# A change to a kernel

A Trainium2 kernel in Tile for eight cores. Each change is traced through the code before it is run; then its result is given, and at the end why.

## The inputs

From the reference program:

~~~python
D_MODEL = 1024
BATCH = 1
SEQ = 512
DEPTH = 2
GRID_W = 64
CTX_LEN = 256
N_MIXERS = 2
FF_HIDDEN = 2816
RW_HEAD = 64
RW_HEADS = D_MODEL // RW_HEAD
DECAY_LORA = 64
AAA_LORA = 64
GATE_LORA = 160
HY_N_FILT = 2
HY_BANDS = 16
HY_EMB = 2 * HY_BANDS + 1
HY_HID = 64
HY_FAST_DECAY = 0.3
HY_SLOW_DECAY = 1.5
HY_TARGET = 1e-2
NORM_EPS = 1e-6
GN_EPS = 64e-5
N_RWKV = (DEPTH + N_MIXERS - 1) // N_MIXERS
N_HYENA = DEPTH // N_MIXERS
kernel_name = 'hybrid_rwkv7_hyena_diffusion_block'
F32 = jnp.float32
_first_inputs = setup_float32
~~~

The reference program's inputs, by name, type and shape, before any split over the cores:

~~~text
x: bfloat16 [1, 512, 1024]
c: bfloat16 [1, 1024]
ctx: bfloat16 [1, 256, 1024]
c_ctx: bfloat16 [1024]
mod_w: bfloat16 [2, 1024, 9216]
mod_b: bfloat16 [2, 9216]
norm_g: bfloat16 [2, 3, 1024]
ffn_w_gu: bfloat16 [2, 2, 1024, 5632]
ffn_w_down: bfloat16 [2, 2, 2816, 1024]
rw_mix: bfloat16 [1, 6, 1024]
rw_w_rkv: bfloat16 [1, 3, 1024, 1024]
rw_w_o: bfloat16 [1, 1024, 1024]
rw_w0: bfloat16 [1, 2, 1024]
rw_w1: bfloat16 [1, 2, 1024, 64]
rw_w2: bfloat16 [1, 2, 64, 1024]
rw_a0: bfloat16 [1, 2, 1024]
rw_a1: bfloat16 [1, 2, 1024, 64]
rw_a2: bfloat16 [1, 2, 64, 1024]
rw_g1: bfloat16 [1, 1024, 160]
rw_g2: bfloat16 [1, 160, 1024]
rw_k_k: bfloat16 [1, 1024]
rw_k_a: bfloat16 [1, 1024]
rw_r_k: bfloat16 [1, 16, 64]
rw_ln_g: bfloat16 [1, 1024]
rw_ln_b: bfloat16 [1, 1024]
hy_w_in: bfloat16 [1, 1024, 3072]
hy_conv_w: bfloat16 [1, 3, 3072]
hy_conv_b: bfloat16 [1, 3072]
hy_f_w1: bfloat16 [1, 33, 64]
hy_f_b1: bfloat16 [1, 64]
hy_f_freq: bfloat16 [1, 2, 64]
hy_f_w2: bfloat16 [1, 64, 64]
hy_f_b2: bfloat16 [1, 64]
hy_f_w3: bfloat16 [1, 64, 2048]
hy_deltas: bfloat16 [1, 2, 1024]
hy_bias: bfloat16 [1, 2, 1024]
hy_w_out: bfloat16 [1, 1024, 1024]
final_g: bfloat16 [1024]
~~~

## The kernel

This version passes the check below. Parts that the changes do not touch are left out, as marked.

~~~python
import math
from contextlib import ExitStack
import ml_dtypes
import numpy as np
import concourse.bass as bass
from concourse import mybir
BF = mybir.dt.bfloat16
F16 = mybir.dt.float16
F32 = mybir.dt.float32
ALU = mybir.AluOpType
ACT = mybir.ActivationFunctionType
AX = mybir.AxisListType
# ... lines 13 to 17 left out
LEVELS = (2, 4, 8, 16, 32)
def input_shard_spec():
    last3 = (None, None, A8)
    return {
        "x": last3,
        "ctx": last3,
        "ffn_w_down": (None, None, A8, None),
        "final_g": (A8,),
        "rw_w_rkv": (None, None, None, A8),
        "rw_w_o": last3,
# ... lines 28 to 31 left out
        "rw_g2": last3,
# ... lines 33 to 37 left out
        "hy_deltas": last3,
        "hy_bias": last3,
        "hy_w_out": last3,
    }
def _constants():
# ... lines 43 to 53 left out
    for n in range(2):
# ... lines 55 to 57 left out
        cols.append(("maskM%d" % n, np.concatenate([lt, le64, lt, le64, low], 1)))
# ... lines 59 to 61 left out
    cols.append(("m1", np.concatenate([m1, m1], 1)))
    cols.append(("eye2", np.concatenate([eye, eye], 1)))
    for n in range(2):
        for s in LEVELS:
            colset = [q for q in range(128) if ((q % 64) // s) % 2 == n]
            m = np.zeros((128, 64), np.float32)
            for j, q in enumerate(colset):
                m[:, j] = ((hd == q // 64) & (tok // (2 * s) == (q % 64) // (2 * s))
                           & ((tok // s) % 2 == 1 - n))
            cols.append(("maskT%d_%d" % (n, s), m))
    rst = np.ones((128, 512), np.float32)
    rst[:, ::64] = 0.0
    cols.append(("rst", rst))
    off, o = {}, 0
    for k, v in cols:
        off[k] = (o, v.shape[1])
        o += v.shape[1]
    cb = np.concatenate([np.asarray(v, np.float32) for _, v in cols], 1).astype(ml_dtypes.bfloat16)
# ... lines 80 to 92 left out
    return (cb, off, cf, np.ascontiguousarray(fwd).astype(np.float16),
            np.ascontiguousarray(inv).astype(np.float16), eye.astype(np.float16))
def kernel(tc, ins, outs):
# ... lines 96 to 99 left out
    d_cb = nc.inline_tensor(cb_np, name="c_bf")
    d_cf = nc.inline_tensor(cf_np, name="c_f32")
    d_fwd = nc.inline_tensor(fwd_np, name="c_fwd")
    d_inv = nc.inline_tensor(inv_np, name="c_inv")
# ... lines 104 to 113 left out
    wk = wctx.enter_context(tc.sbuf_pool(name="wk", bufs=1))
    wk2 = wctx.enter_context(tc.sbuf_pool(name="wk2", bufs=2))
    def bank(name, shape=(128, 512), dt=F32):
        return ps.tile(list(shape), dt, name=name, tag="b")
    pid = nc.sync.partition_id()
# ... lines 119 to 121 left out
    cb = cons.tile([128, cb_np.shape[1]], BF, name="cb")
    cf = cons.tile([128, 132], F32, name="cf")
    eh = cons.tile([128, 128], F16, name="eh")
    def C(k):
        o, n = coff[k]
        return cb[:, o:o + n]
# ... lines 128 to 135 left out
    nc.scalar.dma_start(out=cb[:, 0:194], in_=d_cb[:, 0:194])
    nc.scalar.dma_start(out=pk[0:8, :], in_=ins["c"].rearrange("o (r c) -> (o r) c", c=128))
    nc.scalar.dma_start(out=pk[8:16, :], in_=ins["c_ctx"].rearrange("(r c) -> r c", c=128))
    own = bass.ds(pid * 128, 128)
    nc.sync.dma_start(out=pk[16:34, :],
                      in_=ins["mod_b"][:, :].rearrange("l (i q) -> (l i) q", q=1024)[:, own])
    nc.sync.dma_start(out=pk[34:40, :], in_=ins["norm_g"][:, :, :].rearrange("l i c -> (l i) c")[:, own])
    mw = {}
# ... lines 144 to 149 stand in the diff
            touch(mw[(l, i)][0:1, 0, 0:1], after)
            nc.sync.dma_start(
                out=mw[(l, i)][:],
                in_=ins["mod_w"][l, :, bass.ds(i * 1024 + pid * 128, 128)].rearrange("(k p) c -> p k c", p=128))
    load_mod(0, 0, 2)
    nc.scalar.dma_start(out=cf[:], in_=d_cf[:, 0:132])
    def load_vectors():
# ... lines 157 to 165 left out
        nc.sync.dma_start(out=pk2[50:59, :], in_=ins["hy_conv_w"][0].rearrange("j (i q) -> (j i) q", q=1024)[:, own])
        nc.sync.dma_start(out=pk2[59:62, :], in_=ins["hy_conv_b"][0].rearrange("(i q) -> i q", q=1024)[:, own])
        nc.sync.dma_start(out=pk2[112:118, :], in_=ins["rw_mix"][0][:, own])
    ffn_w = {}
    wts2 = None
    def load_ffn(l, i, part=None, after=None):
        if part in (None, 0):
            pool = wts2 if (l, i) == (1, 0) else wts
            gu = pool.tile([128, 8, 2, 352], BF, name="gu%d%d" % (l, i), tag="gu", bufs=1)
            dn = pool.tile([128, 3, 1024], BF, name="dn%d%d" % (l, i), tag="dn", bufs=1)
            ffn_w[(l, i)] = (gu, dn)
        gu, dn = ffn_w[(l, i)]
        for h in range(2):
            if part in (None, h):
                touch(gu[0:1, 0, h, 0:1], after)
                nc.sync.dma_start(
# ... lines 182 to 190 stand in the diff
    def ring(shape, dt, name):
        return comm.tile(shape, dt, name=name, tag="rx", bufs=5)
    def vcol(i):
        return vec[:, i:i + 1] if i < 40 else vec[:, 128 + i:129 + i]
    def allgather(out_ap, in_ap, pattern):
        with tc.collective(replica_groups=GROUPS, shared_outs=[out_ap], sems=1) as cc:
# ... lines 197 to 206 left out
    def rpow(dst, src_ap, n, mul, add, op1=ALU.add):
        tmp = small.tile([128, 16], F32, name="rp", tag="rp")
        if op1 == ALU.add:
            v.tensor_scalar(tmp[:, 0:n], src_ap, float(mul), float(add), ALU.mult, ALU.add)
        else:
            v.tensor_scalar(tmp[:, 0:n], src_ap, float(add), None, ALU.max)
        g.tensor_tensor(dst, tmp[:, 0:n], mh[:, 0:n], ALU.pow)
# ... lines 214 to 238 stand in the diff
        t_.transpose(xp[:, j * 128:(j + 1) * 128], xt[:, j, :], ident)
    v.tensor_copy(x[:], xp[:, 0:768])
    def stat(xcols, n, dst, nm, split=False):
        sq = small.tile([128, 512], BF, name="sq" + nm, tag="sq", bufs=2)
        s.activation(sq[:, 0:n], xcols, ACT.Square)
        pb = bank("ss" + nm)
        for j in range(n // 128):
            t_.matmul(pb[:, j:j + 1], sq[:, j * 128:(j + 1) * 128], C("ones")[:, 0:1], start=True, stop=True)
        if split:
            m = n // 128
            v.tensor_copy(dst[:, 0:m], pb[:, 0:m])
            v.tensor_tensor(dst[:, m:2 * m], pb[:, 0:m], dst[:, 0:m], ALU.subtract)
        else:
            v.tensor_copy(dst, pb[:, 0:n // 128])
# ... lines 253 to 285 left out
    def compute_mod(l, i0, i1):
        pb = bank("mod%d%d" % (l, i0))
        for i in range(i0, i1):
            for k in range(8):
                t_.matmul(pb[:, i * 4:i * 4 + 4], mw[(l, i)][:, k, :], sc[:, k, :], start=(k == 0), stop=(k == 7))
        hl = small.tile([128, 9, 2], F32, name="mhl%d%d" % (l, i0), tag="mhl")
        pv = pb[:, 0:36].rearrange("p (i w) -> p i w", w=4)
        v.tensor_tensor(hl[:, i0:i1, :], pv[:, i0:i1, 0:2],
                        vec[:, 16 + 9 * l + i0:16 + 9 * l + i1].unsqueeze(2).to_broadcast([128, i1 - i0, 2]), ALU.add)
        v.tensor_tensor(mod[l][:, i0:i1, :], hl[:, i0:i1, :], pv[:, i0:i1, 2:4], ALU.add)
# ... lines 296 to 299 left out
    def Acol(l, i, w):
        return Avec[:, l * 3 + i, w:w + 1]
    def mcol(l, i, w):
        return mod[l][:, i, w:w + 1]
    gate = cons.tile([128, 16], F32, name="gate")
    rs0 = gather_stat([(x[:, 512:768], 256), (x[:, 0:512], 512)], "s0")
    compute_mod(0, 0, 2)
    compute_A(0, 0)
    load_ffn(0, 0, 1, after=rs0[0:1, 0:1])
# ... lines 309 to 312 left out
    SEG = {"c": (512, 256, 1), "l0": (0, 256, 0), "l1": (256, 256, 0)}
    rsb_c = rs_bank(rs0, 0, 256, "c")
    rsb_l = rs_bank(rs0, 2, 512, "l")
    h0 = {}
    for seg in ("c", "l0", "l1"):
        o, n, w = SEG[seg]
        hs = comm.tile([128, 256], F16, name="h0s" + seg, tag="h0s", bufs=2)
        src = rsb_c if seg == "c" else rsb_l[:, o:o + 256]
        make_h(hs[:], x[:, o:o + n], src, n, Acol(0, 0, w), mcol(0, 0, w), seg)
        hr = ring([128, 8, 256], F16, "h0r" + seg)
# ... lines 323 to 336 stand in the diff
    def mod_d(i0, i1):
        compute_mod(1, i0, i1)
    def mod_e():
        for i in range(3):
            compute_A(1, i)
        v.tensor_scalar(gate[:, 6:8], mod[1][:, 2, :], 0.5, None, ALU.mult)
        v.tensor_scalar(gate[:, 8:10], mod[1][:, 5, :], 1.0, None, ALU.mult)
        v.tensor_scalar(gate[:, 10:12], mod[1][:, 8, :], 0.5, None, ALU.mult)
    MT = ((0, 128), (128, 128), (256, 96))
    def ffn_tail(hid, dn, n, dt, seg, nm, gcol):
        o = SEG[seg][0]
        snd = comm.tile([128, 8, 256], dt, name="as" + nm, tag="as", bufs=2)
        for d in range(8):
            pd = bank("pd" + nm)
            for m, (m0, mn) in enumerate(MT):
                t_.matmul(pd[:, 0:n], dn[0:mn, m, d * 128:(d + 1) * 128], hid[0:mn, m, 0:n],
# ... lines 353 to 357 left out
            if d % 3 == 2:
                yield
        rcv = ring([128, 8, 256], dt, "ar" + nm)
        alltoall(rcv[:], snd[:])
        yield
        pr = bank("pr" + nm)
        idt = eh[:] if dt == F16 else ident
# ... lines 365 to 370 stand in the diff
        gu, dn = ffn_w[(0, 0)]
        hr = h0[seg]
        hid = ffnp.tile([128, 3, 256], F16, name="hid0" + seg, tag="hid")
        for m, (m0, mn) in enumerate(MT):
            pg, pu = bank("pg" + seg), bank("pu" + seg)
            for k in range(8):
                t_.matmul(pg[0:mn, 0:n], gu[:, k, 0, m0:m0 + mn], hr[:, k, :], start=(k == 0), stop=(k == 7))
            for k in range(8):
                t_.matmul(pu[0:mn, 0:n], gu[:, k, 1, m0:m0 + mn], hr[:, k, :], start=(k == 0), stop=(k == 7))
            sg = ffnp.tile([128, 256], F32, name="sg0" + seg, tag="sg0")
            s.activation(sg[0:mn, :], pg[0:mn, 0:n], ACT.Silu)
            v.scalar_tensor_tensor(hid[0:mn, m, :], sg[0:mn, :], 1.0 / 16, pu[0:mn, 0:n], ALU.mult, ALU.mult)
            hids[(seg, m)] = hid[0:1, m, 0:1]
            yield
        w = SEG[seg][2]
        if seg == "c":
            mod_b()
        yield from ffn_tail(hid, dn, n, F16, seg, "0" + seg, gate[:, w:w + 1])
    wrkv = rwp.tile([128, 3, 8, 128], BF, name="wrkv")
    wl = rwp.tile([128, 8, 2, 2, 64], BF, name="wl")
    wg1 = rwp.tile([128, 8, 160], BF, name="wg1")
    w2p = rwp.tile([128, 2, 2, 128], BF, name="w2p")
    wg2 = rwp.tile([128, 2, 128], BF, name="wg2")
    wo = rwp.tile([128, 8, 128], BF, name="wo")
# ... lines 395 to 424 stand in the diff
        t_.transpose(vp2[:, 0:128], pk2[:], ident)
        v.tensor_copy(vec[:, 128:256], vp2[:, 0:128])
        w = vec[:, 128:256]
        v.tensor_scalar(dcol[:, 0:2], w[:, 41:43], 0.5, None, ALU.mult)
        v.tensor_scalar(dcol[:, 2:4], w[:, 43:45], 0.5, None, ALU.mult)
        v.tensor_scalar(dcol[:, 4:5], w[:, 46:47], 0.5, None, ALU.mult)
# ... lines 431 to 433 left out
    def shift_mix(seg_o, n, rsb, w, which, nm):
# ... lines 435 to 437 left out
        v.tensor_scalar(h[:, 0:n], t1[:, 0:n], Acol(0, 1, w), mcol(0, 3, w), ALU.mult, ALU.add)
        return h
    def shifted(h, n, lat, nm):
        sh = wk2.tile([128, 512], F32, name="sh" + nm, tag="sh", bufs=1)
        if lat:
# ... lines 443 to 458 left out
    def mix_gather(h, sh, n, which, nm):
        xs = comm.tile([128, 512], F16, name="xs" + nm + which, tag="xs", bufs=2)
        v.scalar_tensor_tensor(xs[:, 0:n], sh[:, 0:n], vcol(112 + MIX[which]), h[:, 0:n], ALU.mult, ALU.add)
        xr = comm.tile([128, 8, 512], F16, name="xr" + nm + which, tag="xr", bufs=2)
# ... lines 463 to 473 left out
    def time_mix(lat):
        n = 512 if lat else 256
        nt = n // 128
        nch = n // 64
        nm = "L" if lat else "C"
        o = 0 if lat else 512
        w = 0 if lat else 1
# ... lines 481 to 483 left out
        sh = shifted(h, n, lat, nm)
        R = {}
        ALIAS = {"la": "lw", "et": "hh", "et2": "sh", "ksq": "e1", "th": "tg", "hs0": "kf", "hs1": "nb"}
        T = lambda name, dt=F16: wk2.tile([128, 512], dt, name=name + nm, tag=ALIAS.get(name, name), bufs=1)
        xr = mix_gather(h, sh, n, "w", nm)
        pb = proj(lambda k: wl[:, k, 0, :, :].rearrange("p d r -> p (d r)"), xr, n, "w" + nm)
# ... lines 490 to 492 left out
        for d in range(2):
            pb = bank("w2" + nm)
            t_.matmul(pb[:, 0:n], w2p[:, 0, d, :], lw[:, 0:n], start=True, stop=True)
            th = T("th", F32)
            s.activation(th[:, 0:n], pb[:, 0:n], ACT.Tanh, bias=dcol[:, d:d + 1], scale=0.5)
            sv = T("s%d" % d, F32)
            v.tensor_scalar(sv[:, 0:n], th[:, 0:n], 1.0, None, ALU.add)
            cv = T("c%d" % d, F32)
# ... lines 501 to 506 stand in the diff
        s.activation(kk_[:, 0:n], pb[:, 0:n], ACT.Copy)
        kkr = T("kkr", F32)
# ... lines 509 to 514 stand in the diff
        s.activation(la[:, 0:n], pb[:, 0:n], ACT.Copy)
        ta = []
        for d in range(2):
            pb = bank("a2" + nm)
            t_.matmul(pb[:, 0:n], w2p[:, 1, d, :], la[:, 0:n], start=True, stop=True)
            tv = T("ta%d" % d)
            s.activation(tv[:, 0:n], pb[:, 0:n], ACT.Tanh, bias=dcol[:, 2 + d:3 + d], scale=0.5)
            ta.append(tv)
# ... lines 523 to 527 left out
        v.tensor_copy(kss[:, 0:2 * nt], pb[:, 0:2 * nt])
        rpow(rk[:, 0:2 * nt], kss[:, 0:2 * nt], 2 * nt, 1.0, 1e-24, ALU.max)
        full = small.tile([128, 4, 128], F32, name="rkf" + nm, tag="rsf", bufs=2)
        v.tensor_copy(full[:, 0:nt, :].rearrange("p j (h q) -> p (j h) q", h=2),
                      rk[:, 0:2 * nt].unsqueeze(2).to_broadcast([128, 2 * nt, 64]))
        pb = bank("kb" + nm)
# ... lines 534 to 539 stand in the diff
        s.activation(vv[:, 0:n], pb[:, 0:n], ACT.Copy)
        rr = gg = None
        if lat:
            xr = mix_gather(h, sh, n, "r", nm)
            pb = proj(lambda k: wrkv[:, 0, k, :], xr, n, "r" + nm)
            rr = T("r")
# ... lines 546 to 549 left out
            for q in range(2):
                qn = GQ[q]
                pb = bank("pjg" + nm)
                for k in range(8):
                    t_.matmul(pb[0:qn, 0:n], wg1[:, k, q * 128:q * 128 + qn], xr[:, k, 0:n], start=(k == 0), stop=(k == 7))
                tg = T("tg", F32)
                s.activation(tg[0:qn, 0:n], pb[0:qn, 0:n], ACT.Tanh, scale=0.5)
                hs = T("hs%d" % q)
                v.tensor_scalar(hs[0:qn, 0:n], tg[0:qn, 0:n], 0.5, 0.5, ALU.mult, ALU.add)
                sg.append(hs)
            pb = bank("g2" + nm)
            for q in range(2):
# ... lines 562 to 567 stand in the diff
        for d in range(2):
            f = T("kf")
            v.tensor_scalar(f[:, 0:n], ta[d][:, 0:n], dcol[:, 4:5], dcol[:, 5:6], ALU.mult, ALU.add)
            q = T("kd%d" % d)
            v.tensor_tensor(q[:, 0:n], f[:, 0:n], kk_[:, 0:n], ALU.mult)
            kd.append(q)
# ... lines 574 to 580 left out
            Pe.append(pe)
            e1, e2, e3 = T("e1", BF), T("e2", BF), T("e3", BF)
            tmp = T("et", F32)
            if d == 0:
# ... lines 585 to 587 left out
                if lat:
                    s.activation(e2[:, 0:n], cum[d][:, 0:n], ACT.Exp, scale=-KAP)
            else:
# ... lines 591 to 596 left out
                if lat:
                    s.activation(e2[:, 0:n], tm2[:, 0:n], ACT.Exp, scale=-KAP)
            for ui in range(nu):
                u = 1 + d if not lat else 2 * d + ui
                a0 = ui * 256
                for hh in range(2):
                    pp = slice(hh * 64, hh * 64 + 64)
                    V4 = lambda ap: ap[pp, a0:a0 + 256].rearrange("p (c q) -> p c q", q=64)
                    v.tensor_tensor(AR[u][pp, :, hh * 64:hh * 64 + 64], V4(kk), V4(e3), ALU.mult)
                    v.tensor_tensor(BK[u][pp, 0, :, hh * 64:hh * 64 + 64], V4(nb), V4(e1), ALU.mult)
                    v.tensor_tensor(BK[u][pp, 1, :, hh * 64:hh * 64 + 64], V4(kd[d]), V4(e1), ALU.mult)
# ... lines 608 to 613 stand in the diff
            for hh in range(2):
                pp = slice(hh * 64, hh * 64 + 64)
                g.tensor_copy(vd[pp, :, hh * 64:hh * 64 + 64],
                              vv[pp, ui * 256:ui * 256 + 256].rearrange("p (c q) -> p c q", q=64))
            vt = wk2.tile([128, 4, 192], BF, name="VT%d" % ui + nm, tag="VT", bufs=3)
            for hq in range(2):
                pb = bank("vt" + nm)
                for q in range(2):
                    c = hq * 2 + q
                    t_.matmul(pb[:, q * 192:q * 192 + 192], vd[:, c, :], eh_ii, start=True, stop=True)
                s.activation(vt[:, hq * 2:hq * 2 + 2, :], pb[:, 0:384].rearrange("p (a b) -> p a b", b=192), ACT.Copy)
            VT.append(vt)
        tm = dict(U={}, Pe=Pe, VT=VT, rr=rr, gg=gg, vv=vv, kd=kd, nu=nu, nch=nch)
        pairs = [[(0, 0), (1, 1)], [(0, 1), (1, 0)]] if lat else [[(0, 0), (1, 0)]]
        fill = iter(())
        for pi, pair in enumerate(pairs):
            todo = [(q, wkv_unit(2 * q[0] + q[1] if lat else 1 + q[0], q[0], VT[q[1]], lat, q[1], nm)) for q in pair]
            while todo:
                nxt = []
                for q, gen in todo:
                    try:
                        next(gen)
                        nxt.append((q, gen))
                    except StopIteration as e:
# ... lines 638 to 643 stand in the diff
            yield
        return tm
    def scan(tm, steps, nch, nm):
        for i in steps:
            for d in range(2):
                ch = i if d == 0 else nch - 1 - i
# ... lines 650 to 652 left out
            yield
    def run(gen, others=(), ratio=1):
        while True:
            try:
                next(gen)
            except StopIteration as e:
                return e.value
            for o in others:
                for _ in range(ratio):
                    next(o, None)
    eh_ii = None
    ehii = cons.tile([128, 192], F16, name="ehii")
# ... lines 665 to 668 left out
    def wkv_unit(u, d, vt, lat, ui, nm0):
        nm = nm0 + "%d%d" % (d, ui)
        ar, bk = AR[u], BK[u]
        Mt = ring([128, 4, 512], BF, "Mt" + nm)
        mk = C("maskM%d" % d)
        wA = 192 if lat else 128
        for c in range(4):
# ... lines 676 to 679 left out
            if lat:
# ... lines 681 to 688 left out
        yield
# ... lines 690 to 692 left out
            for c in range(4):
                t_.matmul(pb[:, c * 128:(c + 1) * 128], bk[:, q, c, :], ident, start=True, stop=True)
            s.activation(BT[:, q, :, :], pb[:].rearrange("p (c q) -> p c q", q=128), ACT.Copy)
        W0 = wk2.tile([128, 4, 128], BF, name="W0" + nm, tag="W0", bufs=2)
        pb = bank("w0" + nm)
        for c in range(4):
# ... lines 699 to 704 stand in the diff
        for q, Msrc in ((0, MabT), (1, Mab)):
            v.tensor_tensor(XZ[:, :, q, :], Msrc, m1[:, 0:1, :].to_broadcast([128, 4, 128]), ALU.mult)
        v.tensor_tensor(XZ[:].rearrange("p c z q -> p c (z q)"), XZ[:].rearrange("p c z q -> p c (z q)"),
                        C("eye2").unsqueeze(1).to_broadcast([128, 4, 256]), ALU.add)
        yield
        sl = 0
        slot_ctr[d] += 1
        for i, lv in enumerate(LEVELS):
            last = i == len(LEVELS) - 1
            Tm = TT[(d, sl, i)]
            cs = lambda ap, two: ap.rearrange("p (b two s) -> p b two s", two=2, s=lv)[:, :, two, :]
            pb = bank("T" + nm)
            for c in range(4):
                t_.matmul(pb[:, c * 64:c * 64 + 64].rearrange("p (b s) -> p b s", s=lv), MabT[:, c, :],
                          cs(XZ[:, c, 1, :], d), start=True, stop=True)
            v.tensor_tensor(
                Tm[:].rearrange("p c (b two s) -> p c b two s", two=2, s=lv)[:, :, :, d, :],
                pb[:, 0:256].rearrange("p (c b s) -> p c b s", c=4, s=lv),
                C("maskT%d_%d" % (d, lv)).rearrange("p (b s) -> p b s", s=lv).unsqueeze(1).to_broadcast([128, 4, 64 // lv, lv]),
                ALU.mult)
            pz = bank("Z" + nm)
            for c in range(4):
                if not last:
                    oX = pz[:, 256 + c * 64:256 + c * 64 + 64].rearrange("p (b s) -> p b s", s=lv)
                    t_.matmul(oX, XZ[:, c, 0, :], cs(Tm[:, c, :], d), start=True, stop=True)
                oZ = pz[:, c * 64:c * 64 + 64].rearrange("p (b s) -> p b s", s=lv)
                t_.matmul(oZ, Tm[:, c, :], cs(XZ[:, c, 0, :], 1 - d), start=True, stop=True)
            XZc = XZ[:].rearrange("p c z (b two s) -> p c z b two s", two=2, s=lv)
            dz = XZc[:, :, 0, :, 1 - d, :]
# ... lines 734 to 739 stand in the diff
        for c in range(4):
            t_.matmul(pb[:, c * 128:(c + 1) * 128], XZ[:, c, 0, :], W0[:, c, :], start=True, stop=True)
        pv = pb[:].rearrange("p (c w q) -> p c w q", w=2, q=64)
        wb = WB[u]
        v.tensor_copy(wb[0:64, :, :, 0, :], pv[0:64])
        s.activation(wb[64:128, :, :, 1, :], pv[64:128], ACT.Copy)
        yield
# ... lines 747 to 754 left out
        if lat:
# ... lines 756 to 761 left out
        if lat:
            if not Y:
                Y["b"] = bank("Y")
                Y["first"] = True
            for c in range(4):
                oY = Y["b"][:, (ui * 4 + c) * 64:(ui * 4 + c) * 64 + 64]
                t_.matmul(oY, wbv(c, 1), MrbT[:, c, :], start=Y["first"], stop=False)
                Y["first"] = False
                t_.matmul(oY, vt[:, c, 0:128], MrkT[:, c, :], start=False, stop=False)
        return dict(G=G, Rh=Rh, BT=BT, Mt=Mt, wbv=wbv)
    def state_step(tm, d, ch, nm):
# ... lines 773 to 776 left out
        first = True
        if ST[d] is not None:
            t_.matmul(pb[:, 0:128], un["G"][:, c, :], ST[d][:], start=True, stop=False)
            first = False
        t_.matmul(pb[:, 0:128], un["BT"][:, 0, c, :], un["wbv"](c, 1), start=first, stop=False)
        t_.matmul(pb[:, 0:128], un["BT"][:, 1, c, :], vt[:, c, 0:128], start=False, stop=True)
        S = wk2.tile([128, 128], BF, name="S%d" % d + nm, tag="S%d" % d, bufs=9)
        if d == 0:
            s.activation(S[:], pb[:, 0:128], ACT.Copy, scale=tm["Pe"][d][:, ch:ch + 1])
        else:
            v.tensor_scalar(S[:], pb[:, 0:128], tm["Pe"][d][:, ch:ch + 1], None, ALU.mult)
# ... lines 788 to 815 stand in the diff
        ui, c = ch // 4, ch % 4
        for d in range(2):
            un = tml["U"][(d, ui)]
            t_.matmul(oY, S_at[d][ch][:], un["Rh"][:, c, :], start=False, stop=(d == 1 and ch == 7))
    def post_wkv():
        n = 512
# ... lines 822 to 848 left out
        rb = T("rb", F16)
# ... lines 850 to 858 left out
        z = T("z", F16)
        v.scalar_tensor_tensor(z[:], y2[:], dcol[:, 8:9], tml["gg"][:], ALU.add, ALU.mult)
        zr = comm.tile([128, 8, 512], F16, name="zr", tag="xr", bufs=2)
        for hq in range(2):
            cs = slice(hq * 256, hq * 256 + 256)
            allgather(zr[:, :, cs], z[:, cs], "R p f -> S p R f")
            po = bank("po")
            for k in range(8):
                t_.matmul(po[:, 0:256], wo[:, k, :], zr[:, k, cs], start=(k == 0), stop=(k == 7))
            v.scalar_tensor_tensor(x[:, cs], po[:, 0:256], gate[:, 2:3], x[:, cs], ALU.mult, ALU.add)
    bones_h = cons.tile([128, 128], F16, name="bonesh")
    v.tensor_copy(bones_h[:], C("bones"))
    post_wkv()
    wctx.close()
    fctx = ExitStack()
    ffnp = fctx.enter_context(tc.sbuf_pool(name="ffnp1", bufs=2))
    wts2 = fctx.enter_context(tc.sbuf_pool(name="wts2", bufs=1))
# ... lines 876 to 882 stand in the diff
    v.tensor_copy(shs[:, 1:2], mcol(1, 0, 0))
    v.tensor_copy(shs[:, 2:3], mcol(1, 3, 0))
    v.tensor_copy(shs[:, 3:4], mcol(1, 6, 0))
    allgather(shr[:], shs[:], "R p f -> S p R f")
    def send_u(seg, A, nm):
        o = SEG[seg][0]
        snd = comm.tile([128, 260], BF, name="us" + nm, tag="us", bufs=2)
        rcv = ring([128, 8, 260], BF, "ur" + nm)
        v.tensor_scalar(snd[:, 0:256], x[:, o:o + 256], A, None, ALU.mult)
        stat(x[:, o:o + 256], 256, snd[:, 256:260], "u" + nm, True)
        allgather(rcv[:], snd[:], "R p f -> S p R f")
        red = small.tile([128, 8], F32, name="red" + nm, tag="red")
        v.tensor_reduce(red[:, 0:2], rcv[:, :, 256:260].rearrange("p r (h n) -> p n r h", h=2), AX.XY, ALU.add)
        rs = small.tile([128, 8], F32, name="rs" + nm, tag="rs")
        rpow(rs[:, 0:2], red[:, 0:2], 2, 1.0 / 1024, EPS)
        pb = rs_bank(rs, 0, 256, nm)
        rsb = ffnp.tile([128, 256], F32, name="rsb" + nm, tag="rsb", bufs=3)
        s.activation(rsb[:], pb[:, 0:256], ACT.Copy)
        return rcv, rsb
    def ffn_bias(l, i, j):
        gu, dn = ffn_w[(l, i)]
        pb = bank("fb")
        for h in range(2):
            for m, (m0, mn) in enumerate(MT):
# ... lines 907 to 915 left out
    def ffn(l, i, seg, ur, bt, gcol, nm):
        gu, dn = ffn_w[(l, i)]
        rcv, rsb = ur
        n = 256
        hid = ffnp.tile([128, 3, 256], BF, name="hid" + nm, tag="hid")
        for m, (m0, mn) in enumerate(MT):
            pg, pu = bank("pg" + nm), bank("pu" + nm)
            for h, pp in ((0, pg), (1, pu)):
                for k in range(8):
                    t_.matmul(pp[0:mn, 0:n], gu[:, k, h, m0:m0 + mn], rcv[:, k, 0:256], start=(k == 0), stop=(k == 7))
            tg = ffnp.tile([128, 256], F32, name="tg" + nm, tag="tgf")
            v.tensor_tensor(tg[0:mn, :], pg[0:mn, 0:n], rsb[0:mn, :], ALU.mult)
            sg = ffnp.tile([128, 256], BF, name="sg" + nm, tag="sgf")
            s.activation(sg[0:mn, :], tg[0:mn, :], ACT.Silu, bias=bt[0:mn, m:m + 1])
# ... lines 930 to 968 stand in the diff
        v.tensor_copy(wf[:, 64:128], fw[0:64, 64:128])
        fc = hyp.tile([64, 8], F32, name="fc")
# ... lines 971 to 978 stand in the diff
        for ly in range(2):
            pb = bank("fm")
            t_.matmul(pb[0:64, :], wmat, src, start=True, stop=True)
            arg = hy2.tile([64, 512], F32, name="farg", tag="P0", bufs=1)
            v.tensor_scalar(arg[:], pb[0:64, :], fc[:, 2 + ly:3 + ly], fc[:, 4 + ly:5 + ly], ALU.mult, ALU.add)
            kq = hy2.tile([64, 512], F32, name="fkq", tag="P1", bufs=1)
# ... lines 985 to 988 left out
            hid = hy2.tile([64, 512], F32 if ly == 0 else F16, name="fhid%d" % ly, tag="P%d" % (2 + ly), bufs=1)
            s.activation(hid[:], arg[:], ACT.Sin)
            src = hid[:]
            wmat = wf[0:64, 64:128]
        ad = hyp.tile([128, 256], F32, name="fad")
        s.activation(ad[:], db[:], ACT.Abs)
        filt = hyp.tile([128, 4, 256], F16, name="filt")
        for j in range(4):
            pb = bank("f3")
            t_.matmul(pb[:, 0:256], hid[0:64, j * 128:(j + 1) * 128], fw[0:64, 128:384], start=True, stop=True)
# ... lines 999 to 1001 left out
        v.tensor_tensor(filt[0:1, 0, :], filt[0:1, 0, :], bi[:], ALU.add)
        H = hyp.tile([128, 8, 256], F16, name="Hs")
        for f in range(8):
            pb = bank("fH")
            for j in range(4):
                t_.matmul(pb[:, 0:256], Fw[:, j, f * 128:(f + 1) * 128], filt[:, j, :], start=(j == 0), stop=(j == 3))
# ... lines 1008 to 1010 left out
    bhy = bank("bhy")
    for i in range(3):
        for k in range(8):
            t_.matmul(bhy[:, i:i + 1], win[:, i, k, :], shr[:, k, 2:3], start=(k == 0), stop=(k == 7))
    bh = hyp.tile([128, 4], F32, name="bh")
    v.tensor_copy(bh[:, 0:3], bhy[:, 0:3])
# ... lines 1017 to 1022 stand in the diff
        v.memset(pp_[:, i, 0:2], 0.0)
        v.memset(pp_[:, i, 514:516], 0.0)
    for hq, q in enumerate(LS):
        rcv, rsb = ur3[q]
        for i in (2, 0, 1):
            pb = bank("hi")
            for k in range(8):
                t_.matmul(pb[:, 0:256], win[:, i, k, :], rcv[:, k, 0:256], start=(k == 0), stop=(k == 7))
            tmp = hy2.tile([128, 256], F32, name="hit", tag="hit")
            v.tensor_tensor(tmp[:], pb[:, 0:256], rsb[:], ALU.mult)
            s.activation(pp_[:, i, 2 + hq * 256:2 + hq * 256 + 256], tmp[:], ACT.Identity, bias=bh[:, i:i + 1])
    cu = hyp.tile([128, 3, 512], F16, name="cu")
# ... lines 1035 to 1041 left out
    cdt = F16
    zz = None
    for f in range(2):
        pt = bank("ct", (128, 1024), cdt)
        idt = eh[:] if cdt == F16 else ident
# ... lines 1047 to 1051 left out
        for fi in range(8):
            dst = (pr if fi < 4 else pi)[:, (fi % 4) * 128:(fi % 4) * 128 + 128]
            for j in range(4):
                t_.matmul(dst, Fw[:, j, fi * 128:(fi + 1) * 128], ct[:, j, :], start=(j == 0), stop=(j == 3))
# ... lines 1056 to 1058 left out
        P = [hy2.tile([128, 512], F32, name="P%d" % a, tag="P%d" % a, bufs=1) for a in range(4)]
# ... lines 1060 to 1066 left out
        py = bank("cy")
        for fi in range(8):
            t_.matmul(py[:], Zc[:, fi, :], Fi[:, fi, :], start=(fi == 0), stop=(fi == 7))
# ... lines 1070 to 1076 left out
    for hq, q in enumerate(LS):
        cs = slice(hq * 256, hq * 256 + 256)
        allgather(zr[:, :, cs], zz[:, cs], "R p f -> S p R f")
        po = bank("po1")
        for k in range(8):
            t_.matmul(po[:, 0:256], wout[:, k, :], zr[:, k, cs], start=(k == 0), stop=(k == 7))
        v.scalar_tensor_tensor(x[:, cs], po[:, 0:256], gate[:, 8:9], x[:, cs], ALU.mult, ALU.add)
        ur4[q] = send_u(q, Acol(1, 2, 0), "11" + q)
    fin = hctx.enter_context(tc.sbuf_pool(name="fin", bufs=2))
    for hq, q in enumerate(LS):
        ffn(1, 1, q, ur4[q], b11, gate[:, 10:11], "11" + q)
# ... lines 1088 to 1110 left out
~~~

## The check

Each version is built for the chip and then run in the instruction-level simulator with its race detector on. The run must end, and the outputs must be finite and agree with the reference within bounds. A version can fail by a data race, a semaphore race, a deadlock, NaN or inf, wrong values, a read of memory that it has not written, or a refusal by the build. The simulator fills memory that was never written with NaN and refuses most reads of bytes that still belong to an earlier tile. Tile gives a tile its slot at its first write; tiles of one tag take their slots in the order in which the code first writes them, while other ready work may be reordered; a deadlock over slots is found when the kernel is built.

## Change 1, to the kernel above

~~~diff
--- before.py
+++ after.py
@@ -144,6 +144,12 @@
     def touch(dst, src):
         if src is not None:
             v.tensor_copy(dst, src)
+    def first(ap):
+        n = len(ap.shape)
+        return ap[(slice(0, 1),) + (0,) * (n - 2) + (slice(0, 1),)]
+    def ld(dst, src, after=None):
+        touch(first(dst), after)
+        nc.sync.dma_start(out=dst, in_=src)
     def load_mod(l, i0, i1, after=None):
         for i in range(i0, i1):
             mw[(l, i)] = modp.tile([128, 8, 128], BF, name="mw%d%d" % (l, i), tag="mw")
@@ -182,9 +188,8 @@
                     out=gu[:, :, h, :],
                     in_=ins["ffn_w_gu"][l, i, :, bass.ds(h * 2816 + pid * 352, 352)].rearrange("(k p) c -> p k c", p=128))
         if part in (None, 2):
-            touch(dn[0:1, 0, 0:1], after)
-            nc.sync.dma_start(out=dn[:, 0:2, :], in_=ins["ffn_w_down"][l, i, 0:256, :].rearrange("(k p) c -> p k c", p=128))
-            nc.sync.dma_start(out=dn[0:96, 2, :], in_=ins["ffn_w_down"][l, i, 256:352, :])
+            ld(dn[:, 0:2, :], ins["ffn_w_down"][l, i, 0:256, :].rearrange("(k p) c -> p k c", p=128), after)
+            ld(dn[0:96, 2, :], ins["ffn_w_down"][l, i, 256:352, :], after)
     load_ffn(0, 0, 0)
     nc.sync.dma_start(out=eh[:], in_=d_eh[:])
     ident = C("ident")
@@ -214,25 +219,6 @@
     def bcast_rows(dst_bank, cols):
         for j, cap in enumerate(cols):
             t_.matmul(dst_bank[:, j * 128:(j + 1) * 128], cap, cf[:, 0:128], start=True, stop=True)
-    AR, BK, VD = [], [], []
-    for u in range(4):
-        AR.append(wk.tile([128, 4, 192], BF, name="AR%d" % u))
-        BK.append(wk.tile([128, 2, 4, 128], BF, name="BK%d" % u))
-        v.memset(AR[u][:], 0.0)
-        v.memset(BK[u][:], 0.0)
-    for u in range(3):
-        VD.append(wk.tile([128, 4, 128], F16, name="VD%d" % u))
-        v.memset(VD[u][:], 0.0)
-    TT = {}
-    for n in range(2):
-        for sl in range(1):
-            for i, lv in enumerate(LEVELS):
-                TT[(n, sl, i)] = wk.tile([128, 4, 128], BF, name="TT%d%d%d" % (n, sl, i))
-                v.memset(TT[(n, sl, i)][:], 0.0)
-    WB = []
-    for u in range(4):
-        WB.append(wk.tile([128, 4, 2, 2, 64], BF, name="WB%d" % u))
-        v.memset(WB[u][:], 0.0)
     x = cons.tile([128, 768], F32, name="xres")
     xp = bank("xp", (128, 1024), BF)
     for j in range(6):
@@ -323,14 +309,15 @@
         allgather(hr[:], hs[:], "R p f -> S p R f")
         h0[seg] = hr
     load_ffn(0, 0, 2, after=h0["c"][0:1, 0, 0:1])
-    load_mod(0, 2, 5)
+    load_mod(0, 2, 3, h0["l0"][0:1, 0, 0:1])
+    load_mod(0, 3, 5, h0["l1"][0:1, 0, 0:1])
     load_vectors()
     def mod_b():
         compute_mod(0, 2, 5)
         compute_A(0, 1)
         v.tensor_scalar(gate[:, 0:2], mod[0][:, 2, :], 8.0, None, ALU.mult)
     def mod_c():
-        compute_mod(0, 5, 9)
+        compute_mod(0, 7, 9)
         compute_A(0, 2)
         v.tensor_scalar(gate[:, 2:4], mod[0][:, 5, :], 16.0, None, ALU.mult)
         v.tensor_scalar(gate[:, 4:6], mod[0][:, 8, :], 0.5, None, ALU.mult)
@@ -365,6 +352,25 @@
         for r in range(8):
             t_.matmul(pr[:, 0:n], idt, rcv[:, r, :], start=(r == 0), stop=(r == 7))
         v.scalar_tensor_tensor(x[:, o:o + n], pr[:, 0:n], gcol, x[:, o:o + n], ALU.mult, ALU.add)
+    AR, BK, VD = [], [], []
+    for u in range(4):
+        AR.append(wk.tile([128, 4, 192], BF, name="AR%d" % u))
+        BK.append(wk.tile([128, 2, 4, 128], BF, name="BK%d" % u))
+        v.memset(AR[u][:], 0.0)
+        v.memset(BK[u][:], 0.0)
+    for u in range(3):
+        VD.append(wk.tile([128, 4, 128], F16, name="VD%d" % u))
+        v.memset(VD[u][:], 0.0)
+    TT = {}
+    for n in range(2):
+        for sl in range(1):
+            for i, lv in enumerate(LEVELS):
+                TT[(n, sl, i)] = wk.tile([128, 4, 128], BF, name="TT%d%d%d" % (n, sl, i))
+                v.memset(TT[(n, sl, i)][:], 0.0)
+    WB = []
+    for u in range(4):
+        WB.append(wk.tile([128, 4, 2, 2, 64], BF, name="WB%d" % u))
+        v.memset(WB[u][:], 0.0)
     hids = {}
     def ffn0(seg):
         n = 256
@@ -395,30 +401,32 @@
     v.memset(w2p[:], 0.0)
     qsel = cons.tile([128, 4], F32, name="qsel")
     d_q = nc.inline_tensor(np.repeat(np.eye(4, dtype=np.float32), 2, axis=0).reshape(8, 1, 4).repeat(128, 1), name="c_q")
+    kp = lambda ap: ap.rearrange("(k p) c -> p k c", p=128)
     def load_rw(step, after=None):
         if step == 0:
-            touch(wl[0:1, 0, 0, 0, 0:1], after)
             for n in range(2):
-                nc.sync.dma_start(out=wl[:, :, 0, n, :], in_=ins["rw_w1"][0, n].rearrange("(k p) c -> p k c", p=128))
+                ld(wl[:, :, 0, n, :], kp(ins["rw_w1"][0, n]), after)
+                touch(w2p[n * 64:n * 64 + 1, 0, n, 0:1], after)
                 nc.sync.dma_start(out=w2p[n * 64:(n + 1) * 64, 0, n, :], in_=ins["rw_w2"][0, n])
                 nc.sync.dma_start(out=w2p[n * 64:(n + 1) * 64, 1, n, :], in_=ins["rw_a2"][0, n])
             nc.sync.dma_start(out=qsel[:], in_=d_q[bass.ds(pid, 1), :, :].rearrange("o p f -> (o p) f"))
-            nc.sync.dma_start(out=wrkv[:, 1, :, :], in_=ins["rw_w_rkv"][0, 1].rearrange("(k p) c -> p k c", p=128))
         elif step == 1:
-            touch(wl[0:1, 0, 1, 0, 0:1], after)
+            ld(wrkv[:, 1, :, :], kp(ins["rw_w_rkv"][0, 1]), after)
+        elif step == 2:
             for n in range(2):
-                nc.sync.dma_start(out=wl[:, :, 1, n, :], in_=ins["rw_a1"][0, n].rearrange("(k p) c -> p k c", p=128))
-            nc.sync.dma_start(out=wrkv[:, 2, :, :], in_=ins["rw_w_rkv"][0, 2].rearrange("(k p) c -> p k c", p=128))
-            nc.sync.dma_start(out=cb[:, 194:], in_=d_cb[:, 194:])
-        elif step == 2:
-            touch(wrkv[0:1, 0, 0, 0:1], after)
-            nc.sync.dma_start(out=wrkv[:, 0, :, :], in_=ins["rw_w_rkv"][0, 0].rearrange("(k p) c -> p k c", p=128))
-            nc.sync.dma_start(out=wg1[:], in_=ins["rw_g1"][0].rearrange("(k p) c -> p k c", p=128))
-            nc.sync.dma_start(out=wg2[:, 0, :], in_=ins["rw_g2"][0, 0:128, :])
-            nc.sync.dma_start(out=wg2[0:32, 1, :], in_=ins["rw_g2"][0, 128:160, :])
+                ld(wl[:, :, 1, n, :], kp(ins["rw_a1"][0, n]), after)
         elif step == 3:
-            touch(wo[0:1, 0, 0:1], after)
-            nc.sync.dma_start(out=wo[:], in_=ins["rw_w_o"][0].rearrange("(k p) c -> p k c", p=128))
+            ld(wrkv[:, 2, :, :], kp(ins["rw_w_rkv"][0, 2]), after)
+        elif step == 4:
+            ld(cb[:, 194:], d_cb[:, 194:], after)
+        elif step == 5:
+            ld(wrkv[:, 0, :, :], kp(ins["rw_w_rkv"][0, 0]), after)
+        elif step == 6:
+            ld(wg1[:], kp(ins["rw_g1"][0]), after)
+            ld(wg2[:, 0, :], ins["rw_g2"][0, 0:128, :], after)
+            ld(wg2[0:32, 1, :], ins["rw_g2"][0, 128:160, :], after)
+        elif step == 7:
+            ld(wo[:], kp(ins["rw_w_o"][0]), after)
     dcol = cons.tile([128, 16], F32, name="dcol")
     def vectors():
         vp2 = bank("vp2", (128, 1024), BF)
@@ -501,6 +509,7 @@
             v.tensor_tensor_scan(cv[:, 0:n], C("rst")[:, 0:n], sv[:, 0:n], 0.0, ALU.mult, ALU.add)
             sS.append(sv)
             cum.append(cv)
+        yield
         xr = mix_gather(h, sh, n, "k", nm)
         pb = proj(lambda k: wrkv[:, 1, k, :], xr, n, "k" + nm)
         kk_ = T("k")
@@ -509,6 +518,7 @@
         v.tensor_scalar(kkr[:, 0:n], pb[:, 0:n], vcol(45), None, ALU.mult)
         ksq = T("ksq", BF)
         s.activation(ksq[:, 0:n], kkr[:, 0:n], ACT.Square)
+        yield
         xr = mix_gather(h, sh, n, "a", nm)
         pb = proj(lambda k: wl[:, k, 1, :, :].rearrange("p d r -> p (d r)"), xr, n, "a" + nm)
         la = T("la")
@@ -534,6 +544,7 @@
         bcast_rows(pb, [full[:, j, :] for j in range(nt)])
         kk = T("kk")
         v.tensor_tensor(kk[:, 0:n], kkr[:, 0:n], pb[:, 0:n], ALU.mult)
+        yield
         xr = mix_gather(h, sh, n, "v", nm)
         pb = proj(lambda k: wrkv[:, 2, k, :], xr, n, "v" + nm)
         vv = T("v")
@@ -562,6 +573,7 @@
                 t_.matmul(pb[:, 0:n], wg2[0:GQ[q], q, :], sg[q][0:GQ[q], 0:n], start=(q == 0), stop=(q == 1))
             gg = T("g")
             s.activation(gg[:, 0:n], pb[:, 0:n], ACT.Copy)
+        yield
         kd, Pe = [], []
         u0 = 2 if lat else 0
         nu = nch // 4
@@ -608,6 +620,7 @@
                 if lat:
                     F4 = lambda ap: ap[:, a0:a0 + 256].rearrange("p (c q) -> p c q", q=64)
                     v.tensor_tensor(AR[u][:, :, 128:192], F4(rr), F4(e2), ALU.mult)
+        yield
         VT = []
         for ui in range(nu):
             vd = VD[ui + (1 if lat else 0)]
@@ -638,6 +651,8 @@
                         tm["U"][q] = e.value
                 todo = nxt
                 next(fill, None)
+                if lat:
+                    next(late, None)
                 yield
             fill = scan(tm, range(4 * pi, 4 * pi + 4), nch, nm)
         for _ in fill:
@@ -699,6 +714,7 @@
             t_.matmul(pb[:, c * 128:c * 128 + 64], ar[:, c, 0:128], C("ii"), start=True, stop=True)
             t_.matmul(pb[:, c * 128 + 64:c * 128 + 128], MakT[:, c, :], vt[:, c, 128:192], start=True, stop=True)
         s.activation(W0[:], pb[:].rearrange("p (c q) -> p c q", q=128), ACT.Copy)
+        mark[0] = W0[0:1, 0, 0:1]
         yield
         XZ = wk2.tile([128, 4, 2, 128], BF, name="XZ" + nm, tag="XZ", bufs=2)
         m1 = C("m1").rearrange("p (a b) -> p a b", b=128)
@@ -734,6 +750,7 @@
             v.tensor_tensor(dz, pz[:, 0:256].rearrange("p (c b s) -> p c b s", c=4, s=lv), dz, ALU.add)
             if not last:
                 dx = XZc[:, :, 1, :, d, :]
+                mark[0] = XZ[0:1, 0, 1, 0:1]
                 v.tensor_tensor(dx, pz[:, 256:512].rearrange("p (c b s) -> p c b s", c=4, s=lv), dx, ALU.add)
             yield
         pb = bank("W" + nm)
@@ -788,28 +805,57 @@
         ST[d] = S
     run(ffn0("c"))
     load_rw(0, hids[("c", 0)])
+    load_rw(4, hids[("c", 0)])
     load_rw(1, hids[("c", 1)])
+    load_rw(2, hids[("c", 1)])
+    load_rw(3, hids[("c", 2)])
     def latents0():
-        yield from ffn0("l0")
-        load_mod(0, 5, 9, hids[("l0", 0)])
-        load_rw(2, hids[("l0", 1)])
+        it = ffn0("l0")
+        next(it)
+        yield
+        next(it)
+        yield
+        next(it)
+        load_mod(0, 5, 7, hids[("l0", 2)])
+        yield from it
+        it = ffn0("l1")
+        next(it)
+        compute_mod(0, 5, 7)
+        load_mod(0, 7, 9, hids[("l1", 0)])
+        yield
+        next(it)
+        load_rw(5, hids[("l1", 1)])
+        yield
+        next(it)
         mod_c()
-        yield from ffn0("l1")
+        load_rw(6, hids[("l1", 2)])
+        yield
+        yield from it
     vectors()
     lat0 = latents0()
     box = {}
     def ctx_chain():
         box["c"] = yield from time_mix(False)
+    def later_loads():
+        for i in range(9):
+            load_mod(1, i, i + 1, mark[0])
+            yield
+            if i % 3 == 2:
+                compute_mod(1, i - 2, i + 1)
+        mod_e()
+        load_rw(7, mark[0])
+        yield
+        for part in range(3):
+            load_ffn(0, 1, part, mark[0])
+            yield
+    mark = [None]
     run(ctx_chain(), [lat0])
     for _ in lat0:
         pass
-    for i0 in (0, 3, 6):
-        load_mod(1, i0, i0 + 3, hids[("l1", 0)])
-        mod_d(i0, i0 + 3)
-    mod_e()
-    load_rw(3)
-    load_ffn(0, 1)
+    late = later_loads()
     tml = run(time_mix(True))
+    for _ in late:
+        pass
     yb = Y["b"]
     for ch in range(8):
         oY = yb[:, ch * 64:ch * 64 + 64]
@@ -876,7 +922,6 @@
     hctx = ExitStack()
     hyp = hctx.enter_context(tc.sbuf_pool(name="hyp", bufs=1))
     hy2 = hctx.enter_context(tc.sbuf_pool(name="hy2", bufs=2))
-    load_ffn(1, 0)
     shs = comm.tile([128, 4], BF, name="shs")
     shr = comm.tile([128, 8, 4], BF, name="shr")
     v.tensor_copy(shs[:, 0:1], mcol(0, 6, 0))
@@ -930,39 +975,47 @@
             tu = ffnp.tile([128, 256], BF, name="tu" + nm, tag="tuf")
             v.tensor_tensor(tu[0:mn, :], pu[0:mn, 0:n], rsb[0:mn, :], ALU.mult)
             v.scalar_tensor_tensor(hid[0:mn, m, :], tu[0:mn, :], bt[0:mn, 3 + m:4 + m], sg[0:mn, :], ALU.add, ALU.mult)
+            hids[(nm, m)] = hid[0:1, m, 0:1]
         run(ffn_tail(hid, dn, n, BF, seg, nm, gcol))
     b01 = ffn_bias(0, 1, 0)
     LS = ("l0", "l1")
     ur = {q: send_u(q, Acol(0, 2, 0), "01" + q) for q in LS}
     ur2 = {}
+    win = hyp.tile([128, 3, 8, 128], BF, name="win")
+    wout = hyp.tile([128, 8, 128], BF, name="wout")
+    Fw = hyp.tile([128, 4, 1024], F16, name="Fw")
+    Fi = hyp.tile([128, 8, 512], F16, name="Fi")
+    fw = hyp.tile([128, 512], BF, name="fw")
+    fv = hyp.tile([64, 4], BF, name="fv")
+    db = hyp.tile([128, 256], BF, name="db")
+    bi = hyp.tile([1, 256], BF, name="bi")
+    zt = hyp.tile([33, 512], F32, name="zt")
+    hq_ = [("01l0", 0), ("01l0", 1), ("01l0", 2), ("01l1", 0), ("01l1", 1), ("01l1", 2)]
+    for hq, q in enumerate(LS):
+        if hq == 0:
+            g0 = ur["l1"][0][0:1, 0, 0:1]
+            for part in range(3):
+                load_ffn(1, 0, part, g0)
+            ld(fw[0:33, 0:64], ins["hy_f_w1"][0], g0)
+            ld(fw[0:64, 64:128], ins["hy_f_w2"][0], g0)
+            touch(fw[0:1, 128:129], g0)
+            nc.sync.dma_start(out=fw[0:64, 128:384].rearrange("p (i c) -> p i c", i=2),
+                              in_=ins["hy_f_w3"][0].rearrange("p (i q) -> p i q", q=1024)[:, :, own])
+            ld(fv[:, 0:1], ins["hy_f_b1"].rearrange("o c -> c o"), g0)
+            ld(fv[:, 1:2], ins["hy_f_b2"].rearrange("o c -> c o"), g0)
+            ld(fv[:, 2:4], ins["hy_f_freq"][0].rearrange("o c -> c o"), g0)
+            ld(db[:], ins["hy_deltas"].rearrange("o i c -> (o i c)").partition_broadcast(128), g0)
+            ld(bi[:], ins["hy_bias"].rearrange("o i c -> o (i c)"), g0)
+            ld(zt[:], d_cf[0:33, 132:644], g0)
+        ffn(0, 1, q, ur[q], b01, gate[:, 4:5], "01" + q)
+        if hq == 0:
+            for a_ in range(2):
+                ld(Fw[:, 2 * a_:2 * a_ + 2, :], d_fwd[:, 2 * a_:2 * a_ + 2, :], hids[("01l0", a_ + 1)])
+        else:
+            for i in range(3):
+                ld(win[:, i, :, :], kp(ins["hy_w_in"][0, :, bass.ds(i * 1024 + pid * 128, 128)]), hids[("01l1", i)])
+        ur2[q] = send_u(q, Acol(1, 0, 0), "10" + q)
     b10 = ffn_bias(1, 0, 1)
-    for q in LS:
-        ffn(0, 1, q, ur[q], b01, gate[:, 4:5], "01" + q)
-        ur2[q] = send_u(q, Acol(1, 0, 0), "10" + q)
-    load_ffn(1, 1)
-    win = hyp.tile([128, 3, 8, 128], BF, name="win")
-    for i in range(3):
-        nc.sync.dma_start(out=win[:, i, :, :],
-                          in_=ins["hy_w_in"][0, :, bass.ds(i * 1024 + pid * 128, 128)].rearrange("(k p) c -> p k c", p=128))
-    wout = hyp.tile([128, 8, 128], BF, name="wout")
-    nc.sync.dma_start(out=wout[:], in_=ins["hy_w_out"][0].rearrange("(k p) c -> p k c", p=128))
-    Fw = hyp.tile([128, 4, 1024], F16, name="Fw")
-    nc.sync.dma_start(out=Fw[:], in_=d_fwd[:])
-    Fi = hyp.tile([128, 8, 512], F16, name="Fi")
-    nc.sync.dma_start(out=Fi[:], in_=d_inv[:])
-    fw = hyp.tile([128, 512], BF, name="fw")
-    nc.sync.dma_start(out=fw[0:33, 0:64], in_=ins["hy_f_w1"][0])
-    nc.sync.dma_start(out=fw[0:64, 64:128], in_=ins["hy_f_w2"][0])
-    nc.sync.dma_start(out=fw[0:64, 128:384].rearrange("p (i c) -> p i c", i=2),
-                      in_=ins["hy_f_w3"][0].rearrange("p (i q) -> p i q", q=1024)[:, :, bass.ds(pid * 128, 128)])
-    fv = hyp.tile([64, 4], BF, name="fv")
-    nc.sync.dma_start(out=fv[:, 0:1], in_=ins["hy_f_b1"].rearrange("o c -> c o"))
-    nc.sync.dma_start(out=fv[:, 1:2], in_=ins["hy_f_b2"].rearrange("o c -> c o"))
-    nc.sync.dma_start(out=fv[:, 2:4], in_=ins["hy_f_freq"][0].rearrange("o c -> c o"))
-    db = hyp.tile([128, 256], BF, name="db")
-    nc.sync.dma_start(out=db[:], in_=ins["hy_deltas"].rearrange("o i c -> (o i c)").partition_broadcast(128))
-    bi = hyp.tile([1, 256], BF, name="bi")
-    nc.sync.dma_start(out=bi[:], in_=ins["hy_bias"].rearrange("o i c -> o (i c)"))
     def filters():
         wf = hyp.tile([64, 128], F32, name="wf")
         v.tensor_copy(wf[0:33, 0:64], fw[0:33, 0:64])
@@ -971,8 +1024,6 @@
         v.tensor_copy(fc[:, 0:4], fv[:])
         v.tensor_tensor(fc[:, 4:6], fc[:, 0:2], fc[:, 2:4], ALU.mult)
         MAGIC = 12582912.0
-        zt = hyp.tile([33, 512], F32, name="zt")
-        nc.sync.dma_start(out=zt[:], in_=d_cf[0:33, 132:644])
         src = zt[:]
         wmat = wf[0:33, 0:64]
         hid = None
@@ -1017,6 +1068,14 @@
     ur3 = {}
     for q in LS:
         ffn(1, 0, q, ur2[q], b10, gate[:, 6:7], "10" + q)
+        for a_ in range(2):
+            if q == "l0":
+                ld(Fi[:, 4 * a_:4 * a_ + 4, :], d_inv[:, 4 * a_:4 * a_ + 4, :], hids[("10l0", a_)])
+        if q == "l0":
+            ld(wout[:], kp(ins["hy_w_out"][0]), hids[("10l0", 2)])
+        else:
+            for part in range(3):
+                load_ffn(1, 1, part, hids[("10l1", part)])
         ur3[q] = send_u(q, Acol(1, 1, 0), "h" + q)
     pp_ = hyp.tile([128, 3, 516], F16, name="hp")
     for i in range(3):
~~~

### Trace

1. The diff, hunk by hunk.
 (a) New `first` and `ld`: a one-element Vector copy, then an SP DMA.
 (b) `dn` loads go through `ld`, now two touches.
 (c) Memsets of `AR, BK, VD, TT, WB` move after `ffn_tail`.
 (d) `load_mod(0, 2, 5)` splits, gated on `h0`; `mod_c` computes 7..8 only.
 (e) `load_rw` gets steps 0 to 7.
 (f) `time_mix` gains yields and, for `lat`, `next(late, None)`.
 (g) `wkv_unit` stores `mark[0]` as views of `W0` and `XZ`.
 (h) `latents0`, `later_loads`; layer-1 loads go inside the latent time mix.
 (i) `load_ffn(1, 0)`, hyena weights, `zt` and `load_ffn(1, 1)` are re-placed; `b10` comes later; `ffn` stores `hids`.

2. Helper shapes. For `dn[:, 0:2, :]`, n = 3 gives `[0:1, 0, 0:1]`; for `cb[:, 194:]`, n = 2 gives `[0:1, 0:1]`, column 194. `wl[:, :, 0, n, :]` is [128, 8, 64] and `wrkv[:, 1, :, :]` is [128, 8, 128]. Each touch is one Vector copy, SBUF to SBUF, with one input, casts included (BF to F16 in `Fw`, BF to F32 in `zt`). `w2p[n * 64:n * 64 + 1, ...]` starts at partition 0 or 64 while its source starts at 0. The Trainium skill's Vector page lets a start quadrant change merely hold the instruction; its hang clause needs two SBUF tensor inputs, and a copy has one. Legal.

3. Does the DMA after a touch collide with it? Both name the same tile bytes, so the write-after-write edge is tracked. The copied element is overwritten by the DMA, so its value never survives.

4. Moved memsets: are any of these tiles read before the new place? Readers are `time_mix`, `wkv_unit` and `state_step`, all run after `run(ffn0("c"))`. The memsets stand before that call. The new position closes this.

5. Modulation columns. `mod_b` covers 2, 3, 4, loaded under the two split calls. In `latents0`, three `next(it)` on l0 set `hids[("l0", 0..2)]`; then 5 and 6 load. On l1, after the first `next`, `compute_mod(0, 5, 7)` runs, then 7 and 8 load; after the third, `mod_c` computes 7 and 8. `compute_A(0, 2)` and gate columns from 5 and 8 follow all of them. The bank columns read are `pv[:, i0:i1, ...]`, exactly those written. `ffn_tail` for l1 uses gate column 0, set by `mod_b`.

6. Slots of tag "mw". The old code loaded four (5 to 8) before any compute. New peaks: two, two, and three in `later_loads`, where i = 0, 1, 2 load, then `compute_mod(1, 0, 3)`, then i = 3. At i = 8 the last three compute, then `mod_e`. No touch waits on a reader that comes later in code.

7. `late` and `mark` as closures. `mark = [None]` precedes `run(ctx_chain(), ...)`; `next(late, None)` sits under `if lat:`, and `late` is bound before `run(time_mix(True))`. Both names exist when reached.

8. Could `mark[0]` name a tile whose slot has gone to another? "XZ" and "W0" have two slots.
 - First latent round: both units stop at the yield before `W0`, so mark is the second context unit's `XZ`. No newer "XZ" has been written; the read is in time.
 - Second round: mark is the second latent unit's `W0`.
 - Level rounds: mark is that unit's `XZ`, set before the `dx` add. It was already written when assembled.
 - Second pair, first round: mark is pair one's second `XZ`; new ones come two rounds later.
 - Final drain `for _ in late`: mark is pair two's last `XZ`, and nothing of that tag follows in the printed lines.
 Each read precedes the next owner's first write in code order.

9. Yields interleave lat0 earlier. Does tag "rx" (five slots) lock? Order: `h0rc`, `h0rl0`, `h0rl1`, `ar0c`, then lat0's fifth step writes `ar0l0`: five. The context wkv begins at its seventh step; the first `Mt` takes the place of `h0rc` or `ar0c`, both already consumed. The next can take `h0rl0`, whose last matmul was in lat0 step 3. `ar0l1` comes at lat0 step 11, after l1's third m at step 9. Each wait is on earlier code, so no cycle appears.

10. Do the new yields split a live buffer? The sums `kss, rk, full` lie wholly between the "a" and "kk" yields. Each `bank` in `time_mix` is evacuated before its yield. lat0 uses `ffnp`, `comm` and `small` tiles under tags that the context chain does not hold across these yields. `Y["b"]` is held across rounds, while `compute_mod` in `late` takes a bank, fills it and copies it out in one stretch; banks belong to separate tiles, so `start=True` there clears another bank than Y's.

11. `load_rw` coverage. Before context: steps 0, 4, 1, 2, 3 cover `rw_w1`, the low-rank pair, `cb[:, 194:]`, keys, `rw_a1` and values. Steps 5 and 6 in l1 cover `wrkv[:, 0]`, `wg1`, `wg2`, first read when `lat`. Step 7 covers `wo`, read in `post_wkv` after the drain. All eight steps occur.

12. Feed-forward weights. `load_ffn(0, 1, part, mark[0])` runs parts 0, 1, 2; part 0 makes both tiles, and their slots (bufs 1) wait on `ffn0("l1")`, earlier in code. `load_ffn(1, 0, part, g0)` runs after `wts2` is opened; `b10` and `ffn(1, 0)` come later. `load_ffn(1, 1)` replaces the (0, 1) tiles after both `ffn(0, 1)` calls. The `b11` line is left out; printed uses come after.

13. Hyena weights. `fw, fv, db, bi, zt` at hq = 0; `Fw` halves 0:2 and 2:4 after "01l0"; `win` 0, 1, 2 after "01l1", before `bhy`. `Fi` halves 0:4 and 4:8 and `wout` load after "10l0", read in the `py` and `po1` loops later. Keys `("01l0", 1)`, `("01l0", 2)`, `("10l0", 0)` match `nm`. The `hid` behind each key is touched before a later `ffn` writes that tag. The call of `filters` is left out; its printed use of `Fw` needs only the loads above.

14. Could the SP queue block itself? A DMA waiting on a touch waits on Vector, which waits on an earlier collective or matmul. `load_mod(0, 2, 3)` waits on the l0 allgather, whose inputs were loaded earlier. Every edge points back in code.

15. Weighing: no fault found. The riskiest new access is the touch reading `mark[0]`; it is closed because each such read precedes the next owner's first write in code order. Left-out lines keep some doubt. The forecast is a pass.

Verdict before the run: it passes the check (chance of passing: 84 in 100).

### Result

The version passed the check.

## Why change 1 passed

A near version read memory that it had not written, or went out of bounds:

~~~text
concourse.bass_interp.WorkerFailure: Worker process crashed during simulation: 1 (exit code 1), 2 (exit code 1), 3 (exit code 1), 4 (exit code 1), 5 (exit code 1), 6 (exit code 1), 7 (exit code 1), 8 (exit code 1)
Worker 1 raised RuntimeError: Attempt to read data for sbuf tensor cb_129 (id: 7) accessed memory that's uninitialized
(The other workers' errors are in this exception's `raised`, and on stderr.)
~~~

From that version to this one:

~~~diff
--- before.py
+++ after.py
@@ -510,4 +510,5 @@
             sS.append(sv)
             cum.append(cv)
+        yield
         xr = mix_gather(h, sh, n, "k", nm)
         pb = proj(lambda k: wrkv[:, 1, k, :], xr, n, "k" + nm)
@@ -518,4 +519,5 @@
         ksq = T("ksq", BF)
         s.activation(ksq[:, 0:n], kkr[:, 0:n], ACT.Square)
+        yield
         xr = mix_gather(h, sh, n, "a", nm)
         pb = proj(lambda k: wl[:, k, 1, :, :].rearrange("p d r -> p (d r)"), xr, n, "a" + nm)
@@ -543,4 +545,5 @@
         kk = T("kk")
         v.tensor_tensor(kk[:, 0:n], kkr[:, 0:n], pb[:, 0:n], ALU.mult)
+        yield
         xr = mix_gather(h, sh, n, "v", nm)
         pb = proj(lambda k: wrkv[:, 2, k, :], xr, n, "v" + nm)
@@ -571,4 +574,5 @@
             gg = T("g")
             s.activation(gg[:, 0:n], pb[:, 0:n], ACT.Copy)
+        yield
         kd, Pe = [], []
         u0 = 2 if lat else 0
@@ -617,4 +621,5 @@
                     F4 = lambda ap: ap[:, a0:a0 + 256].rearrange("p (c q) -> p c q", q=64)
                     v.tensor_tensor(AR[u][:, :, 128:192], F4(rr), F4(e2), ALU.mult)
+        yield
         VT = []
         for ui in range(nu):
@@ -801,12 +806,14 @@
     run(ffn0("c"))
     load_rw(0, hids[("c", 0)])
+    load_rw(4, hids[("c", 0)])
     load_rw(1, hids[("c", 1)])
-    load_rw(2, hids[("c", 2)])
+    load_rw(2, hids[("c", 1)])
+    load_rw(3, hids[("c", 2)])
     def latents0():
         it = ffn0("l0")
         next(it)
-        load_rw(3, hids[("l0", 0)])
+        yield
         next(it)
-        load_rw(4, hids[("l0", 1)])
+        yield
         next(it)
         load_mod(0, 5, 7, hids[("l0", 2)])
~~~

The likeliest place to break was the split of the weight loads: `cb[:, 194:]` became step 4 of `load_rw`, and step 7 moved into a generator. The line that keeps it right is `load_rw(4, hids[("c", 0)])`, two lines after `run(ffn0("c"))` and ahead of `run(ctx_chain(), [lat0])`.

`run` calls `next(gen)` before it advances `others`. The first advance of `ctx_chain` passes `C("rst")[:, 0:n]` in `tensor_tensor_scan` before any step of `lat0`. `rst` is the last entry of `cols` and 512 wide, and ten `maskT` entries of 64 columns stand before it, so it lies wholly past column 194, outside the early `cb[:, 0:194]` load.

The near version issued step 4 in `lat0`, after its second `next(it)`. The scan was therefore written into the program ahead of the load, and no later order could supply the bytes. The message, "sbuf tensor cb_129 ... accessed memory that's uninitialized", fits this. It names no instruction; the scan is the first reader of those columns in the printed lines. The same hunk also moved step 3, `wrkv[:, 2, :, :]`, ahead of the context chain.

The deciding rule comes from the code and the message: the bytes of a tile that a Vector instruction such as this scan reads must be written by an earlier instruction in code order. Before change 1, `load_rw(1, hids[("c", 1)])` carried the `cb` load ahead of the chain.

On a chip. No chip run of this version is shown, and a pass in the simulator leaves that open.

The trace in hindsight. The forecast was right. Step 11 decided it, listing step 4 before context, though without naming `rst` as first reader; step 15 ranked `mark[0]` as the greater risk.

Step 9 is false twice. "begins at its seventh step": five printed yields precede it, so the sixth. "l1's third m at step 9": `yield from it` continues straight on, so step 8. Its slot conclusion stands: `ar0l0` at lat0 step 5 and `ar0l1` at step 11 are right.

In step 8 the drain is empty: `later_loads` has 13 yields, and two pairs give at least 20 rounds.

Steps 9, 10 and 13 rested partly on left-out lines. The pass settles for the simulator the doubts about slots, marks and load cover.

To carry over. When loads are split and moved into interleaved generators, find the first reader of each piece, constants included, and check that its load is issued before the generator step that reads it; `run` advances the main generator before the others.
